# A change to a kernel

A Trainium2 kernel in raw Bass. Each change is traced through the code before it is run; then its result is given, and at the end why.

## The inputs

From the reference program:

~~~python
D_MODEL = 2048
BATCH = 1
SEQ = 256
DEPTH = 2
N_MIXERS = 2
N_HEADS = 16
HEAD_DIM = D_MODEL // N_HEADS
D_FF = 4 * D_MODEL
CONV_WIDTH = 3
Q_BLOCK = 128
N_ATTN_LAYERS = (DEPTH + 1) // 2
N_CONV_LAYERS = DEPTH // 2
N_MOD = 6
DEEPNORM_ALPHA = (2.0 * DEPTH) ** 0.25
DEEPNORM_BETA = (8.0 * DEPTH) ** -0.25
LN_EPS = 1e-5
MOD_INIT_SCALE = 0.1
kernel_name = "hybrid_stickbreak_shortconv_deepnorm_adaln"
_drawn_inputs = setup_inputs
def setup_inputs(seed: int = 0) -> dict:
    key = jax.random.key(seed)
    ks = jax.random.split(key, 20)
    d, f = D_MODEL, D_FF
    nrm = jax.random.normal
    x = nrm(ks[0], (BATCH, SEQ, d), jnp.float32)
    c = nrm(ks[1], (BATCH, d), jnp.float32)
    mod_w = nrm(ks[2], (DEPTH, d, N_MOD * d), jnp.float32) * (d ** -0.5) * MOD_INIT_SCALE
    mod_b = nrm(ks[3], (DEPTH, N_MOD * d), jnp.float32) * 0.01
    ln_g = 1.0 + 0.02 * nrm(ks[4], (DEPTH, 2, d), jnp.float32)
    ln_b = 0.02 * nrm(ks[5], (DEPTH, 2, d), jnp.float32)
    v_col_scale = jnp.concatenate([jnp.ones((2 * d,), jnp.float32),
                                   jnp.full((d,), DEEPNORM_BETA, jnp.float32)])
    attn_w_qkv = nrm(ks[6], (N_ATTN_LAYERS, d, 3 * d), jnp.float32) * (d ** -0.5) * v_col_scale
    attn_w_o = nrm(ks[7], (N_ATTN_LAYERS, d, d), jnp.float32) * (d ** -0.5) * DEEPNORM_BETA
    conv_w_in = nrm(ks[8], (N_CONV_LAYERS, d, 3 * d), jnp.float32) * (d ** -0.5)
    conv_w = nrm(ks[9], (N_CONV_LAYERS, CONV_WIDTH, d), jnp.float32) * (CONV_WIDTH ** -0.5)
    conv_b = nrm(ks[10], (N_CONV_LAYERS, d), jnp.float32) * 0.01
    conv_w_out = nrm(ks[11], (N_CONV_LAYERS, d, d), jnp.float32) * (d ** -0.5) * DEEPNORM_BETA
    mlp_w1 = nrm(ks[12], (DEPTH, d, f), jnp.float32) * (d ** -0.5) * DEEPNORM_BETA
    mlp_b1 = nrm(ks[13], (DEPTH, f), jnp.float32) * 0.01
    mlp_w2 = nrm(ks[14], (DEPTH, f, d), jnp.float32) * (f ** -0.5) * DEEPNORM_BETA
    mlp_b2 = nrm(ks[15], (DEPTH, d), jnp.float32) * 0.01
    return {"x": x, "c": c, "mod_w": mod_w, "mod_b": mod_b, "ln_g": ln_g, "ln_b": ln_b,
            "attn_w_qkv": attn_w_qkv, "attn_w_o": attn_w_o,
            "conv_w_in": conv_w_in, "conv_w": conv_w, "conv_b": conv_b, "conv_w_out": conv_w_out,
            "mlp_w1": mlp_w1, "mlp_b1": mlp_b1, "mlp_w2": mlp_w2, "mlp_b2": mlp_b2}
def setup_inputs(seed=0):
    import zlib
    import numpy as np
    out = dict(_drawn_inputs(seed))
    spreads = {}
    factors = {'mod_b': 5.646, 'conv_b': 8.0, 'mlp_b1': 8.0, 'mlp_b2': 5.372}
    for name, (base, spread) in spreads.items():
        noise = np.random.default_rng([zlib.crc32(name.encode()), seed]).standard_normal(out[name].shape)
        drawn = base * np.exp(spread * noise) if base else spread * noise
        out[name] = __import__('jax').numpy.asarray(drawn.astype(out[name].dtype))
    for name, factor in factors.items():
        out[name] = (out[name] * factor).astype(out[name].dtype)
    return out
~~~

## The kernel

This version passes the check below. Parts that the changes do not touch are left out, as marked.

~~~python
from contextlib import ExitStack
import numpy as np
import concourse.bass as bass
from concourse import mybir
F32 = mybir.dt.float32
F32R = mybir.dt.float32r
ALU = mybir.AluOpType
ACT = mybir.ActivationFunctionType
P = 128
CREDIT_RAW = 8
CREDIT_SPLIT = 4
CREDIT_BANKS = 2
CREDIT_STAGE = 2
SHIFT_M, SCALE_M, GATE_M, SHIFT_F, SCALE_F, GATE_F = range(6)
UNITS = 6
def build_trunk(nc, x, c, mod_w, mod_b, ln_g, ln_b, attn_w_qkv, attn_w_o,
                conv_w_in, conv_w, conv_b, conv_w_out, mlp_w1, mlp_b1, mlp_w2, mlp_b2, out):
    _, T, D = x.shape
    DEPTH = mod_w.shape[0]
    FF = mlp_w1.shape[2]
    KT = D // P
    TT = T // P
    HEADS = KT
    GC = 512
    GT = GC // P
    NCH = 8
    CK = KT // NCH
    NG = D // GC
    FC = FF // D
    SLOTS = 4
    ALPHA = (2.0 * DEPTH) ** 0.25
    EPS = 1e-5
    ZSCALE = float(P) ** -0.5
    LNS = 2 * DEPTH
    assert DEPTH == 2 and T == 2 * P and KT == 16 and conv_w.shape[1] == 3
    W_O = 3 * NG
    W_MLP = [W_O + NG, 0]
    W_CIN = W_MLP[0] + 2 * NG * FC
    W_COUT = W_CIN + 3 * NG
    W_MLP[1] = W_COUT + NG
    W_END = W_MLP[1] + 2 * NG * FC
    W_TAIL = [W_O, W_CIN - NG, W_COUT, W_END - NG]
    N_CHUNKS = W_END * NCH
    S_CONV = NG * FC
    S_MLP = [0, S_CONV + 2 * NG]
    U_MLP = [0, NG * FC + 3 * NG]
    U_CIN = NG * FC
    TURN_AFTER = 0
    QUARTERS = KT // GT
    PART_CH = GT // CK
    QK, QKV = 2 * NG, 3 * NG
    LEADING = 6
    VISITS = ([(0, g, (0,)) for g in range(LEADING)] + [(0, g, (1,)) for g in range(LEADING)]
              + [(0, g, (0, 1)) for g in range(LEADING, QKV)]
              + [(r, g, (0, 1)) for r in range(1, QUARTERS) for g in range(QKV)])
    CHUNKS = [(v, jj) for v, (_, _, jjs) in enumerate(VISITS) for jj in jjs]
    LAST_CHUNK = {v: n for n, (v, _) in enumerate(CHUNKS)}
    N_VISITS = len(VISITS)
    QC = QKV * PART_CH
    BANK0 = N_VISITS - W_O
    def goes_on(v):
        return LEADING <= v < 2 * LEADING or QKV + LEADING <= v < N_VISITS
    MODT = UNITS * KT
    RING = 5
    WIDE = 2 * GC
    WT = WIDE // P
    HALVES = D // WIDE
    UNIT_ORDER = [GATE_M, SHIFT_F, SCALE_F, GATE_F, UNITS + SHIFT_M, UNITS + SCALE_M, UNITS + SHIFT_F,
                  UNITS + GATE_M, UNITS + SCALE_F, UNITS + GATE_F]
    GATES = [GATE_M, GATE_F, UNITS + GATE_M, UNITS + GATE_F]
    STARTS = QUARTERS + 1
    N_BLOCKS = STARTS + HALVES * len(UNIT_ORDER)
    PAIRS = KT // 2
    START_TILES = 2 * PAIRS
    PART_OPS = 2 * PAIRS + 1
    def start_tiles(b):
        return slice(b * GT // 2, (b + 1) * GT // 2) if b < 2 else slice((b - 1) * GT, b * GT)
    def unit_of(b):
        return UNIT_ORDER[(b - STARTS) // HALVES], (b - STARTS) % HALVES
    def block_of(unit, half=HALVES - 1):
        return STARTS + HALVES * UNIT_ORDER.index(unit) + half
    def is_gate(b):
        return b >= STARTS and unit_of(b)[0] in GATES
    def reduced(b):
        return sum(not is_gate(i) for i in range(2, b + 1))
    def mods_written(b):
        return 2 * STARTS + sum(not is_gate(i) for i in range(STARTS, b + 1))
    def chained(i):
        if i < START_TILES:
            return i // PAIRS * PART_OPS + 2 * (i % PAIRS + 1)
        return 2 * PART_OPS + i - START_TILES + 1
    def tile_loaded(i):
        return 16 * sum(2 if s < START_TILES else 1 for s in range(i % RING, i + 1, RING))
    def block_chained(b):
        return PART_OPS * (b + 1) if b < 2 else chained(KT * b - 1)
    AHEAD = 4
    N_O, N_HEADS, N_MLP0 = W_O * NCH, W_O * NCH + SLOTS, W_MLP[0] * NCH
    FIRST_STEP = LEADING
    TILES_FIRST = START_TILES
    X_LOAD, X_TURN = 9, 14
    HEAD_TILES = {s: 1 for s in range(3, 16)} | {16: 2, 17: 2, 18: 2, 19: 1}
    N_HEAD_TILES = sum(HEAD_TILES.values())
    HEADS_BLOCK, HEADS_SUM, HEADS_WRITE = 8, 12, 14
    SUMS_AFTER = {20: 2, 36: 3, 51: 4, 65: 5, 80: 6, 94: 7, N_HEADS + 3: 9, N_HEADS + 20: 10}
    WRITE_AFTER = {21: 2, 40: 3, 55: 4, 69: 5, 84: 6, 98: 7, N_HEADS + 7: 9, N_HEADS + 24: 10}
    TWO_TILES = (10, 14, 18, 28, 38, 48, 58, 68, 78, 86, 92)
    def start_tile(n):
        return PAIRS + (n - 1) * PAIRS // (LEADING - 1)
    def tiles_early(n):
        if n < N_O:
            return 0 if n < FIRST_STEP + 1 else 2 if n in TWO_TILES else 1
        return int(n < N_HEADS + 20)
    H_HIGH_ORDER = [(0, 0), (0, 1), (0, 2), (1, 0), (1, 1), (1, 2), (0, 3), (1, 3)]
    H_LOW_ORDER = [(0, 0), (0, 1), (1, 0), (0, 2), (1, 1), (1, 2), (0, 3), (1, 3)]
    def h_highs(n, t, q):
        return n * TT * NG + H_HIGH_ORDER.index((t, q)) + 1
    def h_lows(n, t, q):
        return n * TT * NG + H_LOW_ORDER.index((t, q)) + 1
    TILES_OF = [tiles_early(n) for n in range(N_MLP0)]
    done = TILES_FIRST + N_HEAD_TILES + sum(TILES_OF)
    for n0, n1, unit in ((N_MLP0 + 8, W_TAIL[1] * NCH + 20, UNITS + SHIFT_F),
                         (W_CIN * NCH + 8, W_COUT * NCH + 20, UNITS + SCALE_F),
                         (W_MLP[1] * NCH + 12, W_MLP[1] * NCH + 160, UNITS + GATE_F)):
        first, last, free = done, block_of(unit) * KT, 0
        TILES_OF += [0] * (n0 - len(TILES_OF))
        while done < last:
            n, now = len(TILES_OF), 0
            wanted = first + (n - n0 + 1) * (last - first) / (n1 - n0)
            while n >= free and done + now < min(wanted, last) and now < 2:
                now += 1
                if (done + now) % KT == 0:
                    SUMS_AFTER[n], WRITE_AFTER[n + 4], free = (done + now) // KT, (done + now) // KT, n + 4
            TILES_OF.append(now)
            done += now
    TILES_OF += [0] * (N_CHUNKS - len(TILES_OF))
    TILE_AT = [TILES_FIRST]
    for n in range(N_CHUNKS):
        TILE_AT.append(TILE_AT[-1] + TILES_OF[n] + (N_HEAD_TILES if n == N_HEADS - 1 else 0))
    assert TILE_AT[-1] == (N_BLOCKS - 1) * KT
    V_C, V_MODB, V_LNG = 0, KT, KT + DEPTH * MODT
    V_LNB = V_LNG + LNS * KT
    V_CW = V_LNB + LNS * KT
    V_CB = V_CW + 3 * KT
    V_B1 = V_CB + KT
    V_ALL = V_B1 + DEPTH * FF // P
    ctx = ExitStack()
    with ctx:
        def sb(name, shape, dt=F32):
            return ctx.enter_context(nc.sbuf_tensor(name, shape, dt))
        def sem(name):
            return ctx.enter_context(nc.semaphore(name))
        with ExitStack() as early:
            q_t = early.enter_context(nc.sbuf_tensor("q_t", [P, KT, T], F32))
            k_t = early.enter_context(nc.sbuf_tensor("k_t", [P, KT, T], F32))
            v_tok = early.enter_context(nc.sbuf_tensor("v_tok", [P, TT, D], F32))
            early.enter_context(nc.sbuf_tensor("under_res", [P, TT, D], F32))
# ... lines 157 to 169 left out
        gated = sb("gated", [P, GT, T + 2])
        ZC = T + P
        sig_rows = stage[:, :, :, :].rearrange("p a g t -> p (a g t)")
        soft = [sig_rows[:, i * ZC:(i + 1) * ZC] for i in range(2)]
        sp = [sig_rows[:, (2 + i) * ZC:(3 + i) * ZC] for i in range(3)]
        probs = sb("probs", [P, 3, ZC])
        vrow = sig_rows[:, 0:5 * P].rearrange("p (b n) -> p b n", b=5)
        vec = sb("vec", [P, V_ALL])
        mod = sb("mod", [P, DEPTH * MODT])
        cond = sb("cond", [P, 2, KT])
        coef = sb("coef", [P, LNS - 1, 3, KT])
        coef0 = sb("coef0", [P, KT])
        ident = sb("ident", [P, P])
        ones = sb("ones", [P, P])
        neg_ones = sb("neg_ones", [P, P])
        neg_tri = sb("neg_tri", [P, P])
        stats = sb("stats", [P, TT, NG, 6])
        sums = sb("sums", [P, WT])
        moments = sb("moments", [P, TT, 2])
        roots = sb("roots", [P, TT, 3])
        SC1, A_, B_ = range(3)
        bank = [ctx.enter_context(nc.psum_tensor(f"bank{i}", [P, 512], F32)) for i in range(8)]
        mod_ps = bank[4]
        z_ps = [bank[0], bank[5], bank[6], bank[7]]
        o_ps = [bank[2][:, 0:T], bank[3][:, 0:T]]
        x_ps = [bank[5], bank[6], bank[7], bank[4]]
        gate_ps = [bank[4], bank[7]]
        def turned_sums(b):
            return bank[4], bank[1 if b == HEADS_BLOCK else 7]
        c_ps = bank[5][:, 0:KT]
        def start_ps(v):
            return bank[2 * (v % 2)], bank[2 * (v % 2) + 1]
        def x_in_ps(k):
            return bank[5 + k % GT // 2][:, T * (k % 2):T * (k % 2 + 1)]
        def h0_pieces(b):
            if b == 0:
                return [(slice(k, k + 1), stage[:, 0, k:k + 1]) for k in range(GT // 2)]
            return [(start_tiles(b), stage[:, 0, GT // 2:GT] if b == 1 else stage[:, (b - 1) % 2])]
        H0_PIECES = [sum(len(h0_pieces(i)) for i in range(b + 1)) for b in range(STARTS)]
        LEAD = 3
        STEPS = HEADS + 3
        c_in = sem("c_in")
        c_turned = sem("c_turned")
        small_in = sem("small_in")
        x_in = sem("x_in")
        gate_in = sem("gate_in")
        rows_in = sem("rows_in")
# ... lines 217 to 234 left out
        mod_reduced = sem("mod_reduced")
# ... lines 236 to 245 left out
        att_z, att_act, att_l = sem("att_z"), sem("att_act"), sem("att_l")
# ... lines 247 to 273 left out
        def flat(t):
            return t.rearrange("p k t -> p (k t)")
# ... lines 276 to 278 left out
        END = W_END - NG + NG - 1
        def chunk_slots(n):
            if n // NCH == END and n % NCH < SLOTS:
                halves = [t[:, :, :].rearrange("p k t -> p (k t)").rearrange("p (s c n) -> p s c n", s=SLOTS, c=CK)
                          for t in (h_high, h_low)]
                return halves[0][:, n % SLOTS], halves[1][:, n % SLOTS]
            return w_high[:, n % SLOTS], w_low[:, n % SLOTS]
# ... lines 286 to 289 left out
        def turned_h(q):
            return sig_rows[:, q * GC:(q + 1) * GC].rearrange("p (m t) -> p m t", m=GT)
        def cols(g):
            return slice(g * GC, (g + 1) * GC)
        def toks(t):
            return slice(t * P, (t + 1) * P)
        block = ctx.enter_context(nc.Block())
        @block.sync
        def _(sp_):
# ... lines 299 to 312 left out
            def load_chunk(n):
                if n < N_O:
                    v, jj = CHUNKS[n]
                    r, g, _ = VISITS[v]
                    k = r * GT + CK * jj
                    src = qkv_rows[:, k:k + CK, g * GC:(g + 1) * GC]
                else:
                    rows, k0, col = weights(n // NCH)
                    k = k0 + CK * (n % NCH)
                    src = rows[:, k:k + CK, col:col + GC]
                sp_.wait_ge(raw_used, n + 1)
                sp_.dma_start(raw[:, n % NCH, :, :], src).then_inc(raw_in[n % NCH], 16)
            def load_tiles(i0, i1):
                for i in range(i0, i1):
# ... lines 327 to 329 left out
                    if b == 0:
                        part, pair = divmod(i, PAIRS)
                        part_cols = slice(part * GC // 2, (part + 1) * GC // 2)
                        for a in range(2):
                            sp_.dma_start(mod_raw[:, i % RING, a * GC:(a + 1) * GC].rearrange("p (u n) -> p u n", u=2),
                                          mod_units[:, 2 * pair + a, 0:2, part_cols]).then_inc(mod_in[i % RING], 16)
                    elif b < QUARTERS:
                        sp_.dma_start(mod_raw[:, i % RING, :].rearrange("p (a n) -> p a n", a=2),
                                      mod_units[:, k, 0:2, b * GC:(b + 1) * GC]).then_inc(mod_in[i % RING], 16)
# ... lines 339 to 346 left out
            load_chunk(0)
            for n in range(1, LEADING):
                load_tiles(start_tile(n), start_tile(n + 1))
                load_chunk(n)
            load_tiles(start_tile(LEADING), START_TILES)
            for n in range(FIRST_STEP, N_HEADS + AHEAD):
                load_chunk(n)
                if n == X_LOAD:
                    sp_.dma_start(res[:, :, GC:D], x_rows[:, :, GC:D]).then_inc(x_in, 16)
                m = n - 1 if n < QC - 1 else n - AHEAD
                if FIRST_STEP <= m and (n < QC - 1 or n >= QC - 2 + AHEAD):
                    load_tiles(TILE_AT[m], TILE_AT[m] + TILES_OF[m])
            heads0 = TILE_AT[N_HEADS] - N_HEAD_TILES
            for i in range(AHEAD):
                load_chunk(N_HEADS + AHEAD + i)
                load_tiles(heads0 + i * N_HEAD_TILES // AHEAD, heads0 + (i + 1) * N_HEAD_TILES // AHEAD)
            load_tiles(TILE_AT[N_HEADS], TILE_AT[N_HEADS + AHEAD])
            for n in range(N_HEADS + 2 * AHEAD, N_CHUNKS):
                load_chunk(n)
                load_tiles(TILE_AT[n - AHEAD], TILE_AT[n - AHEAD + 1])
# ... lines 367 to 373 left out
        def _(pool):
# ... lines 375 to 383 left out
            def causal(t, done):
                v = t.rearrange("p (b q) -> p b q", b=3)[:, 0:3:2, :]
                pool.affine_select(out=v, in_=v, compare_op=ALU.is_gt, fill=0.0, base=0,
                                   pattern=[[0, 2], [1, P]], channel_multiplier=-1).then_inc(done, 1)
# ... lines 388 to 394 left out
            n_coef = [0]
            def step(ins):
                n_coef[0] += 1
                ins.then_inc(coefs, 1)
                pool.wait_ge(coefs, n_coef[0])
            def coefficients(n):
                half = n % 2
                g = vec[:, V_LNG + n * KT:V_LNG + (n + 1) * KT]
                b = vec[:, V_LNB + n * KT:V_LNB + (n + 1) * KT]
                k = coef[:, n]
                nl = (n + 1) // 2
                sh = nl * MODT + (SHIFT_M if half else SHIFT_F) * KT
                sc = sh + KT
                step(pool.tensor_scalar(k[:, SC1], mod[:, sc:sc + KT], 1.0, 1.0, ALU.add, ALU.mult))
                step(pool.tensor_tensor(k[:, A_], k[:, SC1], g, ALU.mult))
                step(pool.tensor_tensor(k[:, B_], k[:, SC1], b, ALU.mult))
                step(pool.tensor_tensor(k[:, B_], k[:, B_], mod[:, sh:sh + KT], ALU.add))
            need = [SCALE_F, UNITS + SCALE_M, UNITS + SCALE_F]
            for n in range(LNS - 1):
# ... lines 414 to 418 left out
        COEF_DONE = [4 * (n + 1) for n in range(LNS - 1)]
        @block.scalar
        def _(act):
# ... lines 422 to 439 left out
            act.wait_ge(turned, 5)
            act.activation(vec[:, 0:V_CW], bank[7][:, 0:V_CW], ACT.Copy).then_inc(turned_out, 1)
            act.activation(vec[:, V_CW:V_ALL], bank[6][:, 0:V_ALL - V_CW], ACT.Copy).then_inc(turned_out, 1)
            def load_gate(n):
                unit = GATES[n]
                col = unit % UNITS * D
                act.dma_start(gate_row[:, :], mod_b[unit // UNITS, col:col + D].partition_broadcast(P)
                              ).then_inc(gate_in, 16)
            def load_rows(n, g_dst, b_dst):
                act.dma_start(g_dst, ln_g[n // 2, n % 2].partition_broadcast(P)).then_inc(rows_in, 16)
                act.dma_start(b_dst, ln_b[n // 2, n % 2].partition_broadcast(P)).then_inc(rows_in, 16)
            def load_y(layer, t):
                act.dma_start(y_tok[:, t, :], mlp_b2[layer].partition_broadcast(P)).then_inc(y_in, 16)
            def load_later(n, g):
                if g == 1:
                    load_gate(n + 1)
                elif n % 2 == 0 and g > 1:
                    load_y(n // 2, g - 2)
            def high(n):
                act.wait_ge(raw_in[n % NCH], n // NCH * 16 + 16)
                act.wait_ge(chunk_mult, n + 1 if n // NCH < END else n - SLOTS + 1)
                act.activation(chunk_slots(n)[0], raw[:, n % NCH], ACT.Copy).then_inc(high_done, 1)
            def highs(w, late=None, first=SLOTS):
                for j in range(first, NCH):
                    high(w * NCH + j)
                    if late and j == SLOTS:
                        late()
                for j in range(SLOTS):
                    high((w + 1) * NCH + j)
                act.wait_ge(chunk_mult, w * NCH + (CREDIT_SPLIT + NCH))
            def soft_log(s):
                e = soft[s % 2]
                act.wait_ge(att_z, s + 1)
                if s >= 2:
                    act.wait_ge(att_sp, s - 1)
                act.activation(e, z_ps[s % 4][:, 0:ZC], ACT.Abs).then_inc(att_act, 1)
                act.wait_ge(att_act, 2 * s + 1)
                act.activation(e, e, ACT.Exp, scale=-1.0).then_inc(att_act, 1)
                act.wait_ge(att_act, 2 * s + 2)
                act.activation(e, e, ACT.Ln, bias=1.0).then_inc(att_l, 1)
            def visit_banks(v):
                r, g, _ = VISITS[v]
                if g >= QK:
                    rows = v_tok[:, :, cols(g - QK)]
                    return [(start_ps(v)[t][:, :], rows[:, t, :]) for t in range(TT)]
                rows = flat((q_t, k_t)[g // NG][:, g % NG * GT:(g % NG + 1) * GT, :])
                return [(start_ps(v)[b][:, :], rows[:, b * 2 * T:(b + 1) * 2 * T]) for b in range(2)]
            def take_out(v):
                act.wait_ge(chunk_mult, LAST_CHUNK[v] + 1 + CREDIT_SPLIT)
                r, g, _ = VISITS[v]
                for src, dst in visit_banks(v):
                    ins = act.activation(dst, src, ACT.Copy,
                                         scale=ZSCALE if r == QUARTERS - 1 and g < NG else 1.0)
                ins.then_inc(parts_out if goes_on(v + 2) else banks_free, 1)
            def put_back(v):
                act.wait_ge(parts_out, sum(goes_on(u) for u in range(2, v + 1)))
                for dst, src in visit_banks(v):
                    ins = act.activation(dst, src, ACT.Copy)
                ins.then_inc(banks_free, 1)
            def make_h0(b):
                act.wait_ge(cond_dve, b + 4)
                act.wait_ge(turned, 5 + max(b, 1))
                for ks, rows in h0_pieces(b):
                    for t in range(ks.start, ks.stop):
                        act.activation(rows[:, t - ks.start, :], x_in_ps(t), ACT.Identity,
                                       scale=coef0[:, t:t + 1], bias=mod[:, t:t + 1]).then_inc(h_act, 1)
                    act.wait_ge(h_act, ks.stop)
                    act.activation(h_high[:, ks, :], rows, ACT.Copy).then_inc(h0_high, 1)
            visit_at = {n + SLOTS: v for v, n in LAST_CHUNK.items()}
            high(0)
            make_h0(0)
            for n in range(1, N_O + SLOTS):
                if n == N_O + SLOTS - 1:
                    for s in range(LEAD):
                        soft_log(s)
                if n in visit_at:
                    v = visit_at[n]
                    take_out(v)
                    if goes_on(v + 2):
                        put_back(v + 2)
                if n == LEADING + 2:
                    make_h0(1)
                high(n)
                if n % QC == QC - 1 and n // QC + 1 < QUARTERS:
                    make_h0(n // QC + 2)
                if n == QC:
                    load_gate(0)
            def empty(par, dst):
                act.activation(dst(0), bank[2 * par][:, :], ACT.Copy)
                act.activation(dst(1), bank[2 * par + 1][:, :], ACT.Copy).then_inc(banks_free, 1)
            def copy_rows(par, dst):
                act.activation(dst[:, 0, :], bank[2 * par][:, :], ACT.Copy)
                act.activation(dst[:, 1, :], bank[2 * par + 1][:, :], ACT.Copy).then_inc(rows_done, 1)
            def output_high(o):
                act.wait_ge(att_o, o + 1)
                act.activation(h_high[:, o, :], o_ps[o % 2], ACT.Copy).then_inc(att_hi, 1)
            for s in range(2, HEADS + 2):
                if LEAD <= s < HEADS:
                    soft_log(s)
                a = s - 2
                act.wait_ge(att_cum, a + 1)
                if a >= 3:
                    act.wait_ge(att_o, a - 2)
                act.activation(probs[:, a % 3, :], z_ps[a % 4][:, 0:ZC], ACT.Exp).then_inc(att_a, 1)
                if s >= 4:
                    output_high(s - 4)
            for o in range(HEADS - 2, HEADS):
                output_high(o)
            def make_h(n, t, q):
                i = (n * TT + t) * NG + q
                act.wait_ge(xn_turned, i + 1)
                if t:
                    act.wait_ge(h_done, h_lows(n, 0, q))
                elif n:
                    act.wait_ge(h_done, h_lows(n - 1, 1, q))
                for m in range(GT):
                    k = q * GT + m
                    ins = act.activation(turned_h(q)[:, m, :], x_ps[i % NG][:, m * P:(m + 1) * P], ACT.Identity,
                                         scale=coef[:, n, A_, k:k + 1], bias=coef[:, n, B_, k:k + 1])
                ins.then_inc(x_free, 1)
            def make_h_high(n, t, q):
                act.wait_ge(x_free, (n * TT + t) * NG + q + 1)
                act.activation(h_high[:, q * GT:(q + 1) * GT, toks(t)], turned_h(q), ACT.Copy).then_inc(h_high_done, 1)
            def make_both(n, t, q):
                make_h(n, t, q)
                make_h_high(n, t, q)
            def root(n, t):
                i = n * TT + t
                var, r = roots[:, t, 0:1], roots[:, t, 1:2]
                act.wait_ge(ln_chain, 5 * i + 2)
                act.activation(r, var, ACT.Ln).then_inc(root_act, 1)
                act.wait_ge(root_act, 2 * i + 1)
                act.activation(r, r, ACT.Exp, scale=-0.5).then_inc(root_act, 1)
# ... lines 573 to 607 left out
            def hidden_group(layer, f, g, late):
                highs(f * (2 * NG) + g + W_MLP[layer], late, SLOTS if f or g else NCH)
                copy_rows(g % 2, rows_loop)
            def turned_hidden(layer, f, g):
# ... lines 612 to 615 left out
                for m in range(GT):
                    at = f * KT + g * GT + b1 + m
                    ins = act.activation(feat[:, m, :], bank[2 * (g % 2) + m // 2][:, T * (m % 2):T * (m % 2 + 1)],
                                         ACT.Relu, bias=vec[:, at:at + 1])
                ins.then_inc(banks_free, 1)
# ... lines 621 to 626 left out
            def mlp(layer):
                for f in range(FC):
                    for g in range(NG):
                        hidden_group(layer, f, g, (lambda: turned_hidden(layer, f, g - 1)) if g else None)
                        if f == 0:
                            load_later(2 * layer, g)
                    if f < FC - 1:
                        for g in range(NG):
                            highs(f * (2 * NG) + g + W_MLP[layer] + NG,
                                  None if g else lambda: turned_hidden(layer, f, NG - 1))
                tail(2 * layer + 1, lambda: turned_hidden(layer, FC - 1, NG - 1))
            tail(0)
            mlp(0)
            def turned_conv(i):
                g, par = i % NG, i % 2
                act.wait_ge(rows_turned, U_CIN + i + 1)
                if i < NG:
                    empty(par, lambda b: flat(y[:, g * GT + 2 * b:g * GT + 2 * b + 2, :]))
                else:
                    act.wait_ge(post_done, CREDIT_STAGE + S_CONV + i - NG)
                    empty(par, lambda b: flat(feat[:, 2 * b:2 * b + 2, :]))
# ... lines 648 to 655 left out
        def _(dve):
# ... lines 657 to 694 left out
            def write_block(b):
                dve.wait_ge(mod_sums, b + 1)
                if not is_gate(b) and b > 1:
                    for i, ps in enumerate(turned_sums(b)):
                        dve.tensor_reduce(sums[:, i * GT:(i + 1) * GT], ps[:, :].rearrange("p (m n) -> p m n", m=GT),
                                          mybir.AxisListType.X, ALU.add).then_inc(mod_reduced, 1)
                    dve.wait_ge(mod_reduced, 2 * reduced(b))
                if b < STARTS:
                    ks = start_tiles(b)
                    n = ks.stop - ks.start
                    dve.wait_ge(turned_out, 2)
                    for part, unit in ((0, SHIFT_M), (1, SCALE_M)):
                        t = unit * KT + ks.start
                        dve.tensor_tensor(mod[:, t:t + n], (sums if b > 1 else mod_ps)[:, n * part:n * (part + 1)],
                                          vec[:, V_MODB + t:V_MODB + t + n], ALU.add).then_inc(mod_done, 1)
                    dve.wait_ge(mod_done, 2 * (b + 1))
                    dve.tensor_scalar(coef0[:, ks], mod[:, t:t + n], 1.0, 1.0, ALU.add, ALU.mult
                                      ).then_inc(cond_dve, 1)
                    return
                unit, half = unit_of(b)
                if is_gate(b):
                    dve.wait_ge(gate_in, 16 * (GATES.index(unit) + 1))
                    for i in range(2):
                        row = gate_row[:, half * WIDE + i * GC:half * WIDE + (i + 1) * GC]
                        dve.tensor_tensor(row, row, gate_ps[i][:, :], ALU.add).then_inc(gate_done, 1)
                    return
                t = unit * KT + half * WT
                dve.tensor_tensor(mod[:, t:t + WT], sums[:, 0:WT], vec[:, V_MODB + t:V_MODB + t + WT],
                                  ALU.add).then_inc(mod_done, 1)
            def low_h0(b):
                pieces = h0_pieces(b)
                for i, (ks, rows) in enumerate(pieces):
                    dve.wait_ge(h0_high, H0_PIECES[b] - len(pieces) + i + 1)
                    dve.tensor_tensor(h_low[:, ks, :], rows, h_high[:, ks, :].bitcast(F32), ALU.subtract
                                      ).then_inc(h0_done, 1)
            def low(n):
                dve.wait_ge(high_done, n + 1)
                high, low_ = chunk_slots(n)
                dve.tensor_tensor(low_, raw[:, n % NCH], high.bitcast(F32), ALU.subtract).then_inc(raw_used, 1)
            def step(n):
                low(n)
                if n in WRITE_AFTER:
                    write_block(WRITE_AFTER[n])
                add_tiles(TILE_AT[n], TILE_AT[n] + TILES_OF[n])
                if n % QC == QC - 1 and n // QC + 1 < QUARTERS:
                    low_h0(n // QC + 2)
            def steps(w, between=None, late=None, late_at=SLOTS, each=None, first=SLOTS):
                for j in range(first, SLOTS + NCH):
                    if between and j == NCH:
                        between()
                    step(w * NCH + j)
                    if late and j == late_at:
                        late()
                    if each:
                        each(j - SLOTS)
            add_tiles(0, PAIRS)
            write_block(0)
            low(0)
            low_h0(0)
            for n in range(1, LEADING):
                add_tiles(start_tile(n), start_tile(n + 1))
                low(n)
            add_tiles(start_tile(LEADING), START_TILES)
            step(LEADING)
            write_block(1)
            step(LEADING + 1)
            low_h0(1)
            for n in range(LEADING + 2, N_O + SLOTS - 1):
                step(n)
            def softplus(s):
                dve.wait_ge(att_l, s + 1)
                if s >= 3:
                    dve.wait_ge(att_cum, s - 2)
                dve.scalar_tensor_tensor(out=sp[s % 3], in0=z_ps[s % 4][:, 0:ZC], scalar=0.0,
                                         in1=soft[s % 2], op0=ALU.max, op1=ALU.add).then_inc(att_sp, 1)
            for s in range(LEAD):
                softplus(s)
            step(N_O + SLOTS - 1)
            head_tile = TILE_AT[N_HEADS] - N_HEAD_TILES
            for s in range(LEAD, STEPS + 1):
                if s < HEADS:
                    softplus(s)
                if s == HEADS_WRITE:
                    write_block(HEADS_BLOCK)
                add_tiles(head_tile, head_tile + HEAD_TILES.get(s, 0))
                head_tile += HEAD_TILES.get(s, 0)
                o = s - 4
                if o < 0:
                    continue
                dve.wait_ge(att_hi, o + 1)
                dve.tensor_tensor(h_low[:, o, :], o_ps[o % 2], h_high[:, o, :].bitcast(F32),
                                  ALU.subtract).then_inc(att_lo, 1)
            def take(n, g, t):
                w = W_TAIL[n] + g
                if g == NG - 1 and t == 0:
                    dve.wait_ge(half_mult, n + 1)
                else:
                    dve.wait_ge(chunk_mult, w * NCH + CREDIT_SPLIT + NCH)
                dve.wait_ge(gate_done, 2 * HALVES * (n + 1))
                ins = dve.scalar_tensor_tensor(out=scaled[:, t, :], in0=gate_row[:, cols(g)], scalar=1.0,
                                               in1=bank[2 * (g % 2) + t][:, :], op0=ALU.add, op1=ALU.mult)
                if t == 0:
                    ins.then_inc(ln_tmp, 1)
# ... lines 798 to 810 left out
            def take_both(n, g):
                for t in range(TT):
                    take(n, g, t)
            def variance(n, t):
                first = 5 * (n * TT + t)
                dve.wait_ge(ln_stat, (n + 1) * NG * TT - (TT - 1 - t))
                dve.bn_aggr(moments[:, t, :], stats[:, t].rearrange("p g s -> p (g s)")).then_inc(ln_chain, 1)
                dve.wait_ge(ln_chain, first + 1)
                dve.tensor_scalar(roots[:, t, 0:1], moments[:, t, 1:2], EPS, 1.0, ALU.add, ALU.mult
                                  ).then_inc(ln_chain, 1)
                dve.wait_ge(ln_chain, first + 2)
            def newton(n, t):
                first = 5 * (n * TT + t)
                var, r, a = (roots[:, t, i:i + 1] for i in range(3))
                dve.wait_ge(root_act, 2 * (n * TT + t + 1))
                dve.scalar_tensor_tensor(out=a, in0=r, scalar=r, in1=var, op0=ALU.mult, op1=ALU.mult
                                         ).then_inc(ln_chain, 1)
                dve.wait_ge(ln_chain, first + 3)
                dve.tensor_scalar(a, a, -0.5, 1.5, ALU.mult, ALU.add).then_inc(ln_chain, 1)
                dve.wait_ge(ln_chain, first + 4)
                dve.tensor_tensor(r, r, a, ALU.mult).then_inc(ln_chain, 1)
                dve.wait_ge(ln_chain, first + 5)
            def normalise(n, t, q):
                dve.tensor_scalar(res[:, t, cols(q)], res[:, t, cols(q)], moments[:, t, 0:1], roots[:, t, 1:2],
                                  ALU.subtract, ALU.mult).then_inc(xn_done, 1)
            def low_h(n, t, q):
                dve.wait_ge(h_high_done, h_highs(n, t, q))
                hs = slice(q * GT, (q + 1) * GT)
                dve.tensor_tensor(h_low[:, hs, toks(t)], turned_h(q), h_high[:, hs, toks(t)].bitcast(F32),
                                  ALU.subtract).then_inc(h_done, 1)
            def residual(n, i):
                rows = res[:, i // HALVES % TT, i % HALVES * WIDE:(i % HALVES + 1) * WIDE]
                part = slice(i % HALVES * WIDE, (i % HALVES + 1) * WIDE)
                dve.wait_ge(rows_in, 32 * (n + 1))
                dve.wait_ge(xn_turned, (n + 1) * TT * NG)
                if i < TT * HALVES:
                    ins = dve.tensor_tensor(rows, rows, g_row[:, part], ALU.mult)
                else:
                    dve.wait_ge(res_done, 2 * TT * HALVES * n + i - TT * HALVES + 1)
                    ins = dve.tensor_tensor(rows, rows, b_row[:, part], ALU.add)
                ins.then_inc(res_done, 1)
            def tail(n, before=None):
# ... lines 853 to 856 left out
                for j in range(SLOTS, NCH):
                    step(last + j)
                    if j == (SLOTS if n < LNS - 1 else NCH - 1):
                        take_both(n, NG - 2)
# ... lines 861 to 864 left out
                variance(n, 0)
                step(after)
                newton(n, 0)
                for q in range(NG - 1):
# ... lines 869 to 872 left out
                low_h(n, 0, 0)
                step(after + 1)
                low_h(n, 0, 1)
                step(after + 2)
                newton(n, 1)
                for q in range(NG):
                    normalise(n, 1, q)
                step(after + 3)
                low_h(n, 1, 0)
                low_h(n, 0, 2)
                low_h(n, 1, 1)
                step(after + 4)
                low_h(n, 1, 2)
                step(after + 5)
                low_h(n, 0, 3)
                step(after + 6)
                low_h(n, 1, 3)
                step(after + 7)
            tail(0)
            def turned_hidden(layer, f, g):
                dve.wait_ge(hidden_high, f * NG + g + layer * NG * FC + 1)
                dve.tensor_tensor(hid_low[:, g * GT:(g + 1) * GT, :], feat,
                                  hid_high[:, g * GT:(g + 1) * GT, :].bitcast(F32), ALU.subtract
                                  ).then_inc(post_done, 1)
            def gather(layer, g):
                n = 2 * layer + 1
                dve.wait_ge(gate_done, 2 * HALVES * (n + 1))
                for t in range(TT):
                    rows = res[:, t, cols(g)]
                    dve.scalar_tensor_tensor(out=scaled[:, t, :], in0=gate_row[:, cols(g)], scalar=1.0,
                                             in1=y_tok[:, t, cols(g)], op0=ALU.add, op1=ALU.mult
                                             ).then_inc(pre_tmp, 1)
                    dve.wait_ge(pre_tmp, (layer * NG + g) * TT + t + 1)
                    dve.scalar_tensor_tensor(out=rows, in0=rows, scalar=ALPHA, in1=scaled[:, t, :],
                                             op0=ALU.mult, op1=ALU.add)
            def up_group(layer, f, g):
                late = (lambda: turned_hidden(layer, f, g - 1)) if g else None
                each = None
                if f == 0 and g == 1:
                    each = lambda i: residual(2 * layer, i)
                if f == FC - 1:
                    each = lambda i: gather(layer, g) if i == 3 else None
                steps(f * (2 * NG) + g + W_MLP[layer], None, late, SLOTS + 1, each, SLOTS if f or g else NCH)
            def down_group(layer, f, g):
                w = f * (2 * NG) + g + W_MLP[layer] + NG
                steps(w, None, None if g else lambda: turned_hidden(layer, f, NG - 1), SLOTS + 1)
                dve.wait_ge(y_in, 16 * TT * (layer + 1))
                dve.wait_ge(chunk_mult, w * NCH + CREDIT_SPLIT + NCH)
                for t in range(TT):
                    yt = y_tok[:, t, cols(g)]
                    ins = dve.tensor_tensor(yt, yt, bank[2 * (g % 2) + t][:, :], ALU.add)
                ins.then_inc(banks_free, 1)
            def mlp(layer):
                for f in range(FC):
                    for g in range(NG):
                        up_group(layer, f, g)
                    if f < FC - 1:
                        for g in range(NG):
                            down_group(layer, f, g)
                tail(2 * layer + 1, lambda: turned_hidden(layer, FC - 1, NG - 1))
# ... lines 933 to 991 left out
        def _(pe):
# ... lines 993 to 999 left out
            for b, n in enumerate(rows):
                dst = bank[7 if b < 3 else 6]
                pe.transpose(dst[:, at[b]:at[b] + n], vrow[0:n, b, :], ident[0:n, 0:n]).then_inc(turned, 1)
            def turn_x(q):
                pe.wait_ge(x_in, 32 if q else 16)
                if q:
                    pe.wait_ge(h0_high, H0_PIECES[q])
                else:
                    pe.wait_ge(cond_dve, 3)
                    pe.wait_ge(turned_out, 2)
                for k in range(GT * q, GT * (q + 1)):
                    for t in range(TT):
                        ins = pe.transpose(x_in_ps(k)[:, toks(t)], res[:, t, k * P:(k + 1) * P], ident[:])
                ins.then_inc(turned, 1)
            turn_x(0)
            def feature_row(dsts, k, wh, wl, first, last):
                for m in range(GT):
                    c = slice(m * P, (m + 1) * P)
                    dst = dsts[m // 2][:, T * (m % 2):T * (m % 2 + 1)]
                    pe.matmul(dst, wh[:, c], h_high[:, k, :], start=first and m % 2 == 0, stop=False,
                              skip_group_check=True)
                    pe.matmul(dst, wh[:, c], h_low[:, k, :], start=False, stop=False, skip_group_check=True)
                    ins = pe.matmul(dst, wl[:, c], h_high[:, k, :], start=False, stop=last,
                                    skip_group_check=True)
                return ins
            def token_row(par, t, k, wh, wl, high, low, first, last):
                dst, c = bank[2 * par + t][:, :], slice(t * P, (t + 1) * P)
                pe.matmul(dst, high[:, k, c], wh, start=first, stop=False, skip_group_check=True)
                pe.matmul(dst, high[:, k, c], wl, start=False, stop=False, skip_group_check=True)
                return pe.matmul(dst, low[:, k, c], wh, start=False, stop=last, skip_group_check=True)
            def turn(u, par, rows):
                pe.wait_ge(rows_done, u + 1)
                for m in range(GT):
                    for t in range(TT):
                        at = T * (m % 2) + P * t
                        ins = pe.transpose(bank[2 * par + m // 2][:, at:at + P], rows[:, t, m * P:(m + 1) * P],
                                           ident[:])
                ins.then_inc(rows_turned, 1)
            def sum_mod(b):
                pe.wait_ge(mod_chain, block_chained(b))
                acc = mod_acc[:, b % 2, :]
                if is_gate(b):
                    for i in range(2):
                        ins = pe.matmul(gate_ps[i][:, :], ones[:], acc[:, cols(i)], start=True, stop=True)
                elif b > 1:
                    for t in range(WT):
                        dst = turned_sums(b)[t // GT][:, t % GT * P:(t % GT + 1) * P]
                        ins = pe.transpose(dst, acc[:, t * P:(t + 1) * P], ident[:])
                else:
                    for t in range(WT // 2):
                        ins = pe.matmul(mod_ps[:, t:t + 1], acc[:, t * P:(t + 1) * P], ones[:, 0:1],
                                        start=True, stop=True)
                ins.then_inc(mod_sums, 1)
            def sum_after(n):
                if n in SUMS_AFTER:
                    sum_mod(SUMS_AFTER[n])
            pe.wait_ge(consts, 6)
            def scores(s):
                z = z_ps[s % 4]
                if s >= 4:
                    pe.wait_ge(att_a, s - 3)
                pe.matmul(z[:, 0:T], k_t[:, s, 0:P], q_t[:, s, :], start=True, stop=False,
                          skip_group_check=True)
                pe.matmul(z[:, T:ZC], k_t[:, s, P:T], q_t[:, s, P:T], start=False, stop=True,
                          skip_group_check=True).then_inc(att_z, 1)
            def lead_scores():
                pe.wait_ge(banks_free, BANK0 + CREDIT_BANKS + W_O - 1)
                for s in range(LEAD):
                    scores(s)
            sum_mod(0)
            for n, (v, jj) in enumerate(CHUNKS):
                r, g, jjs = VISITS[v]
                if jj == jjs[0]:
                    pe.wait_ge(banks_free, v + 1)
                pe.wait_ge(raw_used, CREDIT_RAW + n + 1)
                wh, wl = w_high[:, n % SLOTS], w_low[:, n % SLOTS]
                for kk in range(CK):
                    k = CK * jj + kk
                    pe.wait_ge(h0_done, k + 1 if r == 0 and jj == 0 else H0_PIECES[r + 1])
                    begins, ends = r == 0 and k == 0, k == GT - 1
                    if g < QK:
                        ins = feature_row(start_ps(v), r * GT + k, wh[:, kk, :], wl[:, kk, :], begins, ends)
                    else:
                        for t in range(TT):
                            ins = token_row(v % 2, t, r * GT + k, wh[:, kk, :], wl[:, kk, :], h_high, h_low,
                                            begins, ends)
                ins.then_inc(chunk_mult, 1)
                if n == LEADING - 2:
                    sum_mod(1)
                sum_after(n)
                if n % QC == X_TURN and n // QC + 1 < QUARTERS:
                    turn_x(n // QC + 1)
                if n == N_O - 2:
                    lead_scores()
            def chunk(w, par, j, tiles, high, low):
                pe.wait_ge(raw_used, w * NCH + CREDIT_RAW + j + 1)
                wh, wl = chunk_slots(w * NCH + j)
                for kk in range(CK):
                    for t in tiles:
                        k = CK * j + kk
                        ins = token_row(par, t, k, wh[:, kk, :], wl[:, kk, :], high, low, k == 0, k == KT - 1)
                return ins
            def group(w, par, high, low, ready=None, hook=None, hook_at=TURN_AFTER):
                pe.wait_ge(banks_free, w + BANK0 + 1)
                for j in range(NCH):
                    if ready:
                        ready(j)
                    chunk(w, par, j, range(TT), high, low).then_inc(chunk_mult, 1)
                    if hook and j == hook_at:
                        hook()
                    sum_after(w * NCH + j)
            def last_group(w, par, high, low, ready=None):
                pe.wait_ge(banks_free, w + BANK0 + 1)
                alone = 0 if w == END else SLOTS
                for j in range(alone):
                    if ready:
# ... lines 1116 to 1125 left out
            def turn_xn(n, t):
                for q in range(NG):
                    i = (n * TT + t) * NG + q
                    pe.wait_ge(xn_done, i + 1)
                    if i >= NG:
                        pe.wait_ge(x_free, i - NG + 1)
                    for m in range(GT):
                        at = (q * GT + m) * P
                        ins = pe.transpose(x_ps[i % NG][:, m * P:(m + 1) * P], res[:, t, at:at + P], ident[:])
                    ins.then_inc(xn_turned, 1)
            def first_group(n):
                w = W_TAIL[n] + NG
                pe.wait_ge(banks_free, w + BANK0 + 1)
                for t in range(TT):
                    for j in range(SLOTS):
                        pe.wait_ge(h_done, h_lows(n, t, j * CK // GT))
                        ins = chunk(w, 0, j, (t,), h_high, h_low)
                        if t:
                            ins.then_inc(chunk_mult, 1)
                        elif j == SLOTS - 2:
                            turn_xn(n, 1)
                for j in range(SLOTS, NCH):
# ... lines 1148 to 1150 left out
            def sums(a):
                z, m = z_ps[a % 4], sp[a % 3]
                pe.wait_ge(att_spm, a + 1)
                pe.matmul(z[:, 0:T], neg_tri[:], m[:, 0:T], start=False, stop=False, skip_group_check=True)
                pe.matmul(z[:, P:T], neg_ones[:], m[:, T:ZC], start=False, stop=False, skip_group_check=True)
                pe.matmul(z[:, T:ZC], neg_tri[:], m[:, T:ZC], start=False, stop=True,
                          skip_group_check=True).then_inc(att_cum, 1)
            def output(o):
                dst = o_ps[o % 2]
                if o == 0:
                    pe.wait_ge(banks_free, BANK0 + CREDIT_BANKS + W_O)
                pe.wait_ge(att_am, o + 1)
                if o >= 2:
                    pe.wait_ge(att_lo, o - 1)
                pe.matmul(dst, v_tok[:, 0, o * P:(o + 1) * P], probs[:, o % 3, 0:T],
                          start=True, stop=False, skip_group_check=True)
                pe.matmul(dst[:, P:T], v_tok[:, 1, o * P:(o + 1) * P], probs[:, o % 3, T:ZC],
                          start=False, stop=True, skip_group_check=True).then_inc(att_o, 1)
            def heads(s):
                if LEAD <= s < HEADS:
                    scores(s)
                if 2 <= s < HEADS + 2:
                    sums(s - 2)
                if s >= 3:
                    output(s - 3)
# ... lines 1176 to 1179 left out
            def o_ready(j):
                pe.wait_ge(att_lo, CK * (j + 1))
            def o_ready_first(j):
                if j in (1, 2):
                    heads(STEPS - 3 + j)
                o_ready(j)
            def tail(n, high, low, ready, first_ready, before=None):
                w0 = W_TAIL[n]
                for g in range(NG - 1):
                    group(w0 + g, g % 2, high, low, ready if g else first_ready, None if g else before)
                last_group(w0 + NG - 1, (NG - 1) % 2, high, low, ready)
                if n < LNS - 1:
                    turn_xn(n, 0)
                    first_group(n)
# ... lines 1194 to 1201 left out
                    def ready(j):
                        pe.wait_ge(post_done, sf + CREDIT_STAGE + CK * j // GT + 1)
                    def last_up():
                        turn(uf + NG - 1, (NG - 1) % 2, rows_loop)
# ... lines 1206 to 1213 left out
            def conv_ready(j):
                pe.wait_ge(post_done, CREDIT_STAGE + S_CONV + NG + CK * j // GT + 1)
            tail(2, hid_high, hid_low, conv_ready, conv_ready, lambda: turn(U_CIN + 3 * NG - 1, 1, rows_loop))
            mlp(1)
_INS = ["x", "c", "mod_w", "mod_b", "ln_g", "ln_b", "attn_w_qkv", "attn_w_o", "conv_w_in", "conv_w",
        "conv_b", "conv_w_out", "mlp_w1", "mlp_b1", "mlp_w2", "mlp_b2"]
def kernel(**inputs):
# ... lines 1221 to 1224 left out
    for name in _INS:
        a = np.ascontiguousarray(inputs[name])
        arrays[f"in_{name}"] = a
        args.append(nc.dram_tensor(f"in_{name}", a.shape, mybir.dt.from_np(a.dtype), kind="ExternalInput").ap())
    shape = inputs["x"].shape
    out = nc.dram_tensor("out", shape, F32, kind="ExternalOutput").ap()
# ... lines 1231 to 1234 left out
~~~

## The check

Each version is built for the chip and then run in the instruction-level simulator with its race detector on. The run must end, and the outputs must be finite and agree with the reference within bounds. A version can fail by a data race, a semaphore race, a deadlock, NaN or inf, wrong values, a read of memory that it has not written, or a refusal by the build. The simulator fills memory that was never written with NaN and refuses most reads of bytes that still belong to an earlier tile.

## Change 1, to the kernel above

~~~diff
--- before.py
+++ after.py
@@ -190,7 +190,7 @@
         SC1, A_, B_ = range(3)
         bank = [ctx.enter_context(nc.psum_tensor(f"bank{i}", [P, 512], F32)) for i in range(8)]
         mod_ps = bank[4]
-        z_ps = [bank[0], bank[5], bank[6], bank[7]]
+        z_ps = [bank[5], bank[0], bank[6], bank[7]]
         o_ps = [bank[2][:, 0:T], bank[3][:, 0:T]]
         x_ps = [bank[5], bank[6], bank[7], bank[4]]
         gate_ps = [bank[4], bank[7]]
@@ -509,8 +509,10 @@
             high(0)
             make_h0(0)
             for n in range(1, N_O + SLOTS):
-                if n == N_O + SLOTS - 1:
-                    for s in range(LEAD):
+                if n == N_O:
+                    soft_log(0)
+                elif n == N_O + SLOTS - 1:
+                    for s in range(1, LEAD):
                         soft_log(s)
                 if n in visit_at:
                     v = visit_at[n]
@@ -759,7 +761,7 @@
             write_block(1)
             step(LEADING + 1)
             low_h0(1)
-            for n in range(LEADING + 2, N_O + SLOTS - 1):
+            for n in range(LEADING + 2, N_O + 1):
                 step(n)
             def softplus(s):
                 dve.wait_ge(att_l, s + 1)
@@ -767,7 +769,10 @@
                     dve.wait_ge(att_cum, s - 2)
                 dve.scalar_tensor_tensor(out=sp[s % 3], in0=z_ps[s % 4][:, 0:ZC], scalar=0.0,
                                          in1=soft[s % 2], op0=ALU.max, op1=ALU.add).then_inc(att_sp, 1)
-            for s in range(LEAD):
+            softplus(0)
+            for n in range(N_O + 1, N_O + SLOTS - 1):
+                step(n)
+            for s in range(1, LEAD):
                 softplus(s)
             step(N_O + SLOTS - 1)
             head_tile = TILE_AT[N_HEADS] - N_HEAD_TILES
@@ -1064,7 +1069,7 @@
                           skip_group_check=True).then_inc(att_z, 1)
             def lead_scores():
                 pe.wait_ge(banks_free, BANK0 + CREDIT_BANKS + W_O - 1)
-                for s in range(LEAD):
+                for s in range(1, LEAD):
                     scores(s)
             sum_mod(0)
             for n, (v, jj) in enumerate(CHUNKS):
@@ -1089,7 +1094,9 @@
                 sum_after(n)
                 if n % QC == X_TURN and n // QC + 1 < QUARTERS:
                     turn_x(n // QC + 1)
-                if n == N_O - 2:
+                if n == N_O - 5:
+                    scores(0)
+                elif n == N_O - 2:
                     lead_scores()
             def chunk(w, par, j, tiles, high, low):
                 pe.wait_ge(raw_used, w * NCH + CREDIT_RAW + j + 1)
~~~

### Trace

1. The diff, hunk by hunk.
   - `z_ps` becomes `[bank[5], bank[0], bank[6], bank[7]]`: heads 0, 4, 8, 12 move to bank 5, and heads 1, 5, 9, 13 to bank 0.
   - ACT: `soft_log(0)` moves from n = 99 to n = 96; `soft_log(1)` and `soft_log(2)` stay at 99.
   - DVE: the step loop stops after `step(96)`.
   - DVE: `softplus(0)` follows, then `step(97)` and `step(98)`, then `softplus(1)` and `softplus(2)`.
   - PE: `lead_scores` issues only heads 1 and 2.
   - PE: `scores(0)` is issued after chunk 91.

2. Numbers. NG = 4, KT = 16, NCH = 8, CK = 2, QKV = 12, W_O = 12, N_O = 96, QC = 24. VISITS has 6 + 6 + 6 + 36 = 54 entries, so BANK0 = 42. Quarter r = 3 covers visits 42 to 53 and chunks 72 to 95. Visit 51 has chunks 90 and 91, visit 52 has 92 and 93, visit 53 has 94 and 95. Even visits use banks 0 and 1; odd visits use banks 2 and 3.

3. Are q and k of head 0 final when `scores(0)` runs after chunk 91? They come from visit 42 (g = 0) and visit 46 (g = 4). `take_out(46)` is at ACT n = 81 + 4 = 85. Before chunk 90, PE executes `pe.wait_ge(banks_free, v + 1)` with v + 1 = 52. That is two credits and fifty increments, the last being `put_back(51)`, issued at n = 91 after `take_out(49)`. ACT is strict FIFO, and `put_back` waits on `parts_out` for the take-outs behind it, 46 included. The operands are ready.

4. Is bank 5 free at chunk 91? Its previous tenants are the `x_in_ps` transposes. The last `turn_x` is at n = 62 (62 % 24 = 14), and `make_h0(4)` reads them on ACT at n = 71. DVE `low_h0(4)` waits for `h0_high`, and PE waits for `h0_done` at `H0_PIECES[4]` before r = 3. The bank is read out. The sums at 80 and 94 use banks 4 and 7, so they do not touch it.

5. Bank 0 for `scores(1)`: `lead_scores` waits for banks_free ≥ 42 + 2 + 11 = 55, two credits and visits 0 to 52 emptied. `take_out(52)` is on ACT at n = 97, and its chunk_mult value of 98 is met after chunk 93. Bank 0 is empty there.

6. Could the moved waits deadlock? ACT at n = 96 waits for att_z ≥ 1, given by PE after chunk 91; that needs only `low(91)` and `high(91)`, which are earlier. DVE after `step(96)` waits for att_l ≥ 1, from ACT before `high(96)` in program order, and `step(96)` itself waits for high_done 97, which ACT issues after `soft_log(0)`. PE chunk 95 needs raw_used for `low(95)`. No cycle appears. The att_z, att_act and att_l values still rise in head order 0, 1, 2, so `2 * s + 1` remains consistent.

7. The end of the heads with bank 0. The last head in it is now 13 instead of 12. The output projection's group 0 overwrites bank 0 with chunk 0. `o_ready_first` issues heads(17) and heads(18) at j = 1 and 2, so heads(16) should precede, although the loop that calls it is left out. In heads(16), `output(13)` waits for att_am ≥ 14, one stage after ACT's exp of head 13; the Pool lines that give it are left out. This reuse looks closed.

8. What did the old position of `softplus(0)` order, besides its own data? Previously DVE ran `step(98)` before `softplus(0)`. `WRITE_AFTER` holds `98: 7`, so `step(98)` runs `write_block(7)`. STARTS = 5 and HALVES = 2: blocks 5 and 6 are GATE_M, block 7 is the first half of SHIFT_F, not a gate. It therefore runs `dve.tensor_reduce(... ps ...)` over `turned_sums(7)`, which is bank 4 and bank 7, since only block 8 takes bank 1. PE wrote those banks in `sum_mod(7)` at n = 94.

9. Who writes bank 7 next? `z_ps[3]` is bank 7, written by `scores(3)` in `heads(3)`. `scores` waits on att_a only `if s >= 4`, so head 3 has no wait of its own. On PE the printed waits between `sum_mod(7)` and it, besides `h0_done` for chunk 95, are:
   - raw_used for chunk 95, meaning DVE `low(95)`;
   - banks_free 55, from ACT;
   - in heads(2), `sums(0)` with `pe.wait_ge(att_spm, 1)`.
   The `output(0)` wait in heads(3) comes after `scores(3)`. `sum_mod` waits only on mod_chain, and no printed PE line waits on mod_reduced or mod_done after the reduction of block 7.

10. Does att_spm ≥ 1 still cover DVE's reading of bank 7? It follows `softplus(0)`'s att_sp increment through Pool (masking lines left out). Before the change `softplus(0)` was behind `step(98)` on DVE, so the chain ran: block 7 reduced, softplus(0), att_spm, `sums(0)`, `scores(3)`. Now `softplus(0)` comes after `step(96)` and before `step(97)`; att_spm = 1 proves nothing about `step(98)`. The lines 1176 to 1179 are left out; the loop that calls `heads` sits there, and the printed `heads` already places `scores` first in its step.

11. How close are the two in time? ACT n = 97 empties visit 52, releasing PE's `lead_scores`; PE then runs scores 1 and 2, chunk 95, `sums(0)` and `scores(3)`. From the same point ACT continues with `high(97)` and `high(98)`, and DVE must do `low(97)`, the tiles of step 97, `low(98)` and only then the two reductions, the bank 7 one second. Nothing makes PE stay behind DVE. `scores(3)` with start=True may overwrite the sums or hit the bank during the read. The Trainium skill's page "PSUM — Partial Sum Buffer" says a TensorE write and a VectorE read in the same bank and quadrant at once is a collision that the hardware does not arbitrate.

12. SBUF side: soft[0] and sp[0] lie in `stage`. Its last printed user before is `low_h0(4)` in step 71, earlier on DVE than `step(96)`; ACT's `soft_log(0)` reaches that point behind `high` calls that wait chunk_mult, themselves behind h0_done. This part holds.

13. Weighing. Bank 5, bank 0, operands and progress all close. The fault is the lost order between DVE's `write_block(7)` reading bank 7 and PE's `scores(3)` writing it: the edge existed only through `softplus(0)`'s old place. A detector working by ordering should report it whatever the timing, before any wrong shift value could be compared. The forecast is a data race on PSUM bank 7.

Verdict before the run: it fails with a data race (chance of passing: 8 in 100).

### Result

The version failed with a data race.

~~~text
PsumBankConflict: PSUM bank conflict (core 0): DVE READ(bank7) and the earlier PE WRITE(bank7) both use PSUM bank 7, partitions 0-31, and nothing orders them: the earlier instruction is PE instruction #2013 and engine DVE is only synchronized with PE instructions through #1992.
Prior Instruction I-12259 :  PE Matmult out=[dt.float32@bank7_set+256:[[512, 128], [1, 128]]] in=[dt.float32@q_t_set+896:[[4096, 128], [1, 128]], dt.float32@k_t_set+896:[[4096, 128], [1, 128]]] start_tensor_calc=False stop_tensor_calc=True tile_size=(128, 128) tile_position=(0, 0)  update:S[att_z]++1
Current Instruction I-6749 : DVE TensorReduce out=[dt.float32@sums_set+4:[[8, 128], [1, 4]]] in=[dt.float32@bank7_set:[[512, 128], [128, 4], [1, 128]]] op=AluOpType.add axis=AxisListType.X  update:S[mod_reduced]++1
~~~

## Trying a fix

Steps 8 to 10 found this: the DVE read is `write_block(7)`'s second reduction, and PE #2013 is head 3's second matmul (896 = 3 * 256 + 128). PE needs its own `mod_reduced` wait before `scores(3)`, sparing the early `softplus(0)`.

~~~diff
--- before.py
+++ after.py
@@ -1062,4 +1062,6 @@
             def scores(s):
                 z = z_ps[s % 4]
+                if s == LEAD:
+                    pe.wait_ge(mod_reduced, 2 * reduced(7))
                 if s >= 4:
                     pe.wait_ge(att_a, s - 3)
~~~

Blocks 2, 3, 4 and 7 are reduced, so the count is 8, reached only after both reads of block 7; DVE waits for 8 itself before adding more. Deadlock is the new risk, but `step(98)` needs only chunk 94 and earlier sums from PE, all ahead of `scores(3)`. Block 7 is the only write in steps 97 and 98. A hidden fault in left-out head lines remains possible, though bank 0's reuse looks ordered. Chance of passing: 90 in 100.

The patched version passed the check.

The run confirms that the wait orders `scores(3)` behind block 7's reductions without deadlock; the patched version was not run on a chip. It cures the fault and keeps the new bank order and early `scores(0)`. It gives up overlap of head 3's scores with the reductions. One correction: "needs only chunk 94 and earlier sums from PE" omits `scores(0)`, which `step(98)` also needs through `softplus(0)`; it too is ahead of `scores(3)` on PE.

## Why change 1 failed

The deciding rule is that two engines' accesses to one PSUM bank and quadrant need an order; the Trainium skill's page "PSUM — Partial Sum Buffer" gives it. Before the change, DVE's queue order, with `step(98)` ahead of `softplus(0)`, supplied it together with PE's wait on `att_spm` in `sums(0)`, which follows `softplus(0)` through Pool.

A chip could be harmed, depending on timing (not run): where PE comes first, `scores(3)` overwrites columns 0 to 383 that DVE still has to sum.

The trace in hindsight. The forecast was right, and steps 8 to 10 decided it. The counts hold on recount: 54 visits, BANK0 42, banks_free 55 as two credits plus 53 increments, `take_out(46)` at n = 85.

Steps 7, 9 and 10 lean partly on left-out Pool lines and the left-out loop that calls `heads`. The first result settles the doubt about order before `scores(3)`. The patched version keeps the new bank order and the early `scores(0)`, so the conclusions of steps 3 to 7 and 12 meet no objection in the simulator.

To carry over. When an instruction is moved earlier on its queue, list the unrelated work it used to follow: a semaphore it feeds may have been the only thing ordering that work's PSUM accesses before another engine's next access to the same bank and quadrant.
